# A change to a kernel

A Trainium2 kernel in Tile for eight cores. Each change is traced through the code before it is run; then its result is given, and at the end why.

## The inputs

From the reference program:

~~~python
D_MODEL = 1024
BATCH = 1
SEQ = 256
DEPTH = 2
N_MIXERS = 2
N_A_LAYERS = (DEPTH + 1) // 2
N_B_LAYERS = DEPTH // 2
EPS = 1e-6
D_FF = ((8 * D_MODEL // 3 + 127) // 128) * 128
A_DK = 128
A_DV = 128
A_HEADS = D_MODEL // A_DK
A_CONV = 4
A_CHUNK = 64
B_HD = 64
B_HEADS = D_MODEL // B_HD
B_KV_HEADS = 4
B_WINDOW = 128
B_BLOCK = 128
kernel_name = "hybrid_gdn_swa_sink_macaron"
_drawn_inputs = setup_float32
def setup_float32(seed: int = 0) -> dict:
    key = jax.random.key(0)
    ks = iter(jax.random.split(key, 32))
    f32 = jnp.float32
    nrm = lambda shape, scale: jax.random.normal(next(ks), shape, f32) * scale
    gain = lambda shape: 1.0 + 0.02 * jax.random.normal(next(ks), shape, f32)
    D = D_MODEL
    a_in_cols = 2 * A_HEADS * A_DK + 2 * A_HEADS * A_DV + 2 * A_HEADS
    b_in_cols = (B_HEADS + 2 * B_KV_HEADS) * B_HD
    dt = jnp.exp(jax.random.uniform(next(ks), (N_A_LAYERS, A_HEADS), f32, np.log(1e-3), np.log(1e-1)))
    return {
        "x": jax.random.normal(next(ks), (BATCH, SEQ, D), f32),
        "ffn1_norm": gain((DEPTH, D)),
        "ffn1_w_gu": nrm((DEPTH, D, 2 * D_FF), D ** -0.5),
        "ffn1_w_down": nrm((DEPTH, D_FF, D), D_FF ** -0.5),
        "mix_norm": gain((DEPTH, D)),
        "ffn2_norm": gain((DEPTH, D)),
        "ffn2_w_gu": nrm((DEPTH, D, 2 * D_FF), D ** -0.5),
        "ffn2_w_down": nrm((DEPTH, D_FF, D), D_FF ** -0.5),
        "a_w_in": nrm((N_A_LAYERS, D, a_in_cols), D ** -0.5),
        "a_w_conv": nrm((N_A_LAYERS, A_CONV, 2 * A_HEADS * A_DK + A_HEADS * A_DV), A_CONV ** -0.5),
        "a_A_log": jnp.log(jax.random.uniform(next(ks), (N_A_LAYERS, A_HEADS), f32, 1.0, 16.0)),
        "a_dt_bias": dt + jnp.log(-jnp.expm1(-dt)),
        "a_out_norm": gain((N_A_LAYERS, A_DV)),
        "a_w_out": nrm((N_A_LAYERS, A_HEADS * A_DV, D), (A_HEADS * A_DV) ** -0.5),
        "b_w_in": nrm((N_B_LAYERS, D, b_in_cols), D ** -0.5),
        "b_b_in": nrm((N_B_LAYERS, b_in_cols), 0.02),
        "b_sinks": nrm((N_B_LAYERS, B_HEADS), 1.0),
        "b_w_out": nrm((N_B_LAYERS, B_HEADS * B_HD, D), (B_HEADS * B_HD) ** -0.5),
        "b_b_out": nrm((N_B_LAYERS, D), 0.02),
        "final_norm": gain((D,)),
    }
def setup_float32(seed=0):
    import zlib
    import numpy as np
    out = dict(_drawn_inputs(seed))
    spreads = {}
    factors = {'ffn1_norm': 4.236,
     'mix_norm': 2.841,
     'ffn2_norm': 5.599,
     'a_out_norm': 5.77,
     'b_b_in': 18.434,
     'b_sinks': 28.48,
     'b_b_out': 28.976,
     'final_norm': 8.025}
    for name, (base, spread) in spreads.items():
        noise = np.random.default_rng([zlib.crc32(name.encode()), seed]).standard_normal(out[name].shape)
        drawn = base * np.exp(spread * noise) if base else spread * noise
        out[name] = __import__('jax').numpy.asarray(drawn.astype(out[name].dtype))
    for name, factor in factors.items():
        out[name] = (out[name] * factor).astype(out[name].dtype)
    return out
def setup_inputs():
    return {k: jnp.asarray(v).astype(jnp.bfloat16) for k, v in setup_float32(0).items()}
~~~

## The kernel

This version passes the check below. Parts that the changes do not touch are left out, as marked.

~~~python
import numpy as np
import concourse.bass as bass
import concourse.tile as tile
from concourse import mybir
BF = mybir.dt.bfloat16
F32 = mybir.dt.float32
AF = mybir.ActivationFunctionType
OP = mybir.AluOpType
AX = mybir.AxisListType
G8 = [list(range(8))]
EIGHT = ("core_a", "core_b", "hbm")
NEG = -1.0e30
# ... lines 13 to 25 left out
def _consts():
    i = np.arange(128)
    row, col = i[:, None], i[None, :]
    eye = (row == col).astype(np.float32)
    upper = (row <= col).astype(np.float32)
    def blk(n):
        return (row // n == col // n)
    f = [eye, upper, upper]
    f32 = np.concatenate(f, axis=1).astype(np.float32)
    b = [
        eye,
        0.5 * eye,
        ((row < col) & blk(16)).astype(np.float32),
# ... lines 39 to 48 stand in the diff
    return f32, b16
def kernel(tc, ins, outs):
    nc = tc.nc
    out = outs[0]
    cf_np, cb_np = _consts()
    cf_d = nc.inline_tensor(cf_np, name="constf")
    import ml_dtypes
    cb_d = nc.inline_tensor(cb_np.astype(ml_dtypes.bfloat16), name="constb")
    V, A, T, P, S = nc.vector, nc.scalar, nc.tensor, nc.gpsimd, nc.sync
    with tc.sbuf_pool(name="const", bufs=1) as cp, \
            tc.sbuf_pool(name="work", bufs=2) as wp, \
            tc.psum_pool(name="ps", bufs=2) as pp:
        def ps(tag, shape=(128, 512), dt=F32, bufs=2):
            return pp.tile(list(shape), dt, tag=tag, name=tag, bufs=bufs)
        cnt = [0]
        def sb(shape, dt, name, bufs=2):
            return wp.tile(shape, dt, tag=name, name=name, bufs=bufs)
        pid = nc.sync.partition_id()
        kvo = (pid // 2) * 64
        xin = cp.tile([128, 2, 1024], BF, name="xin")
        cb = cp.tile([128, cb_np.shape[1]], BF, name="cb")
        cf = cp.tile([128, cf_np.shape[1]], F32, name="cf")
        stack = cp.tile([28, 128], BF, name="stack")
        xown = cp.tile([128, 2, 128], BF, name="xown")
        wgu = {(l, f): cp.tile([128, 8, 2, 352], BF, name=f"wgu{l}{f}") for l in range(2) for f in (1, 2)}
        wd = {(l, f): cp.tile([128, 3, 1024], BF, name=f"wd{l}{f}") for l in range(2) for f in (1, 2)}
        wa = cp.tile([128, 8, 514], BF, name="wa")
        wao = cp.tile([128, 1024], BF, name="wao")
        wb = cp.tile([128, 8, 320], BF, name="wb")
        wbo = cp.tile([128, 1024], BF, name="wbo")
        alog = cp.tile([128, 1], BF, name="alog")
        adt = cp.tile([128, 1], BF, name="adt")
        aon = cp.tile([128, 128], BF, name="aon")
        bv = cp.tile([128, 64], BF, name="bv")
        snk = cp.tile([128, 2], BF, name="snk")
        fnw = cp.tile([128, 1024], BF, name="fnw")
        bsrc = ins["b_b_in"][0:1, :]
        gate = [None]
        def ld(out_, in_, eng=None):
            i = (eng or S).dma_start(out=out_, in_=in_)
# ... lines 89 to 100 stand in the diff
        asrc = ins["a_w_in"][0].rearrange("(c p) n -> p c n", p=128)
        def load_wa(s):
            ld(wa[:, :, s * 128:s * 128 + 128], asrc[:, :, bass.ds(pid * 128 + s * 1024, 128)])
        def load_ab():
            with nc.allow_non_contiguous_dma(reason="two gate columns"):
                for s in range(2):
                    ld(wa[:, :, 512 + s:513 + s], asrc[:, :, bass.ds(pid + 4096 + 8 * s, 1)])
        bws = ins["b_w_in"][0].rearrange("(c p) n -> p c n", p=128)
        A.dma_start(out=cb[:, 0:128], in_=cb_d[:, 0:128])
        A.dma_start(out=stack[0:8, :], in_=ins["ffn1_norm"][0:1, :].rearrange("l (c f) -> (l c) f", f=128))
        A.dma_start(out=xin[:, 0, :], in_=ins["x"][0, 0:128, :])
        A.dma_start(out=xin[:, 1, :], in_=ins["x"][0, 128:256, :])
        load_gu(0, 1, 0, 8)
        load_wd(0, 1)
# ... lines 115 to 153 stand in the diff
        def cfs(i):
# ... lines 155 to 161 stand in the diff
        ones8 = cp.tile([8, 128], F32, name="ones8")
        V.memset(ones8[:], 1.0)
        mhalf = cp.tile([128, 4], F32, name="mhalf")
        V.memset(mhalf[:], -0.5)
# ... lines 166 to 169 left out
        tabs = []
        def after(inst, prev):
            tc.add_manual_dep(inst.ins, prev.ins.name, mybir.DependencyInfo(mybir.DependencyClass.NoSync, mybir.DependencyReason.DATA), reason="one table set at a time")
        def act(**kw):
            i = A.activation(**kw)
            tabs.append(i)
            return i
        def preload(func):
# ... lines 178 to 181 left out
            tabs.append(i)
        wt = cp.tile([128, 28], F32, name="wt")
# ... lines 184 to 186 left out
        st_dst = [[cp.tile([8, 128], F32, name=f"rt{s}{h}") for h in range(2)] for s in range(NSUB - 1)]
        x32 = [cp.tile([128, 128], F32, name=f"x32_{h}") for h in range(2)]
        x32w = [cp.tile([128, 128], F32, name=f"x32w_{h}") for h in range(2)]
        for grp in (a2a_dst, ag_dst):
# ... lines 191 to 197 stand in the diff
            def sent():
                gate[0] = cc.last_trigger.ins.name
                for f_ in load_plan(nex[0]):
                    f_()
                nex[0] += 1
            def a2a(src, s, h):
                sem = sems.pop(0)
                n = cc.remote_dma_broadcast_einops(a2a_dst[s][h][:], src[:], remote_sem=sem, rearrange="R p S t -> S p R t")
                cc.wait_inc(sem, n, acquire=[a2a_dst[s][h][:]])
                sent()
            def ag(src, s, h):
                sem = sems.pop(0)
                n = cc.remote_dma_broadcast_einops(ag_dst[s][h][:], src[:], remote_sem=sem, repeat="R p t -> S p R t")
# ... lines 211 to 213 left out
            def ag_stat(src, s, h):
                sem = sems.pop(0)
                n = cc.remote_dma_broadcast_einops(st_dst[s][h][:], src[:], remote_sem=sem, repeat="R p t -> S (R p) t")
                cc.wait_inc(sem, n, acquire=[st_dst[s][h][:]])
                sent()
# ... lines 219 to 223 left out
            for h in range(2):
                ss = sb([128, 1], F32, "ss0")
                junk = sb([128, 1024], BF, "src")
                A.activation(out=junk[:], in_=xin[:, h, :], func=AF.Square, accum_out=ss[:])
                m = sb([128, 1], F32, "rsm")
                V.tensor_scalar(out=m[:], in0=ss[:], scalar1=1.0 / 1024, scalar2=1e-6, op0=OP.mult, op1=OP.add)
                rs[h] = sb([128, 1], F32, "rsr")
                P.tensor_tensor(out=rs[h][:], in0=m[:], in1=mhalf[:, 0:1], op=OP.pow)
                t = sb([128, 8, 128], BF, "xT0")
                for q in range(2):
                    pt = ps("d", (128, 1024), BF)
                    for c in range(4):
                        T.transpose(pt[:, c * 128:(c + 1) * 128], xin[:, h, (4 * q + c) * 128:(4 * q + c + 1) * 128], eye)
                    V.tensor_tensor(out=t[:, 4 * q:4 * q + 4, :], in0=pt[:, 0:512].rearrange("p (c t) -> p c t", c=4),
# ... lines 238 to 244 stand in the diff
                if part == 0:
                    pt = ps("t", (128, 1024), BF)
                    for h in range(2):
                        T.transpose(pt[:, h * 128:(h + 1) * 128], xown[:, h, :], eye)
                    for h in range(2):
                        V.tensor_copy(out=x32[h][:], in_=pt[:, h * 128:(h + 1) * 128])
                        V.tensor_scalar(out=x32w[h][:], in0=x32[h][:], scalar1=wt[:, 8:9], scalar2=None, op0=OP.mult)
            def stat_col(s, h):
                pc = ps("c", bufs=1)
                T.matmul(pc[:, 0:1], lhsT=st_dst[s][h][:], rhs=ones8[:, 0:1], start=True, stop=True)
                m = sb([128, 1], F32, "rsm")
                V.tensor_scalar(out=m[:], in0=pc[:, 0:1], scalar1=1.0 / 1024, scalar2=1e-6, op0=OP.mult, op1=OP.add)
                rs[h] = sb([128, 1], F32, "rsr")
                P.tensor_tensor(out=rs[h][:], in0=m[:], in1=mhalf[:, 0:1], op=OP.pow)
            def rr_row(h):
                pc = ps("c", bufs=1)
                T.matmul(pc[:, 0:128], lhsT=rs[h][:].to_broadcast([128, 128]), rhs=eyef, start=True, stop=True)
# ... lines 262 to 271 stand in the diff
                stat = None
                if s > 0:
                    xT[h] = ag_dst[s - 1][h]
                pg = pg_next.pop() if s == 0 and h == 1 else ps("gu", bufs=3)
                pa, pb = ps("gu", bufs=3), ps("t" if s == 0 and h == 0 else "gu", bufs=2 if s == 0 and h == 0 else 3)
                parts = ((pa, 0, 256), (pb, 256, 352))
                sg = sb([128, 352], F32, "sg")
                hh = sb([128, 352], BF, "hh")
                hT = sb([128, 3, 128], BF, "hT")
                ph = ps("t", (128, 1024), BF)
                def g_mm(c):
                    T.matmul(pg[:, 0:352], lhsT=xT[h][:, c, :], rhs=w[:, c, 0, :], start=c == 0, stop=c == 7)
                def u_mm(c, i):
                    p_, c0, c1 = parts[i]
                    T.matmul(p_[:, 0:c1 - c0], lhsT=xT[h][:, c, :], rhs=w[:, c, 1, c0:c1], start=c == 0, stop=c == 7)
                def silu():
                    act(out=sg[:], in_=pg[:, 0:352], func=AF.Silu, scale=rs[h][:])
# ... lines 289 to 294 stand in the diff
                            g_mm(c)
                    silu()
                    if h == 0:
                        pg1 = ps("gu", bufs=3)
# ... lines 299 to 383 stand in the diff
                V.tensor_scalar(out=neA[:, 0:1], in0=neA[:, 1:2], scalar1=-1.0, scalar2=None, op0=OP.mult)
# ... lines 385 to 391 stand in the diff
                    for c in range(8):
                        T.matmul(dst, lhsT=wa[:, c, i * 128:(i + 1) * 128], rhs=x_[:, c, :], start=c == 0, stop=c == 7)
                    pq[i] = dst
                proj(1, ps("gu", bufs=3)[:, 0:128])
                stat_col(0, h)
                hrs = sb([128, 1], F32, "hrs")
                V.tensor_scalar(out=hrs[:], in0=rs[h][:], scalar1=0.5, scalar2=None, op0=OP.mult)
                pab = ps("t")
# ... lines 400 to 402 left out
                pq02 = ps("gu", bufs=3)
# ... lines 404 to 408 left out
                qkv = sb([128, 3, 128], BF, "qkv")
# ... lines 410 to 447 left out
                rqk = sb([128, 2], F32, "rqk")
                qkn = sb([128, 4, 128], BF, "qkn")
                qkT = sb([128, 4, 128], BF, "qkT")
                def l2(i):
                    c_ = slice(i, i + 1)
                    V.scalar_tensor_tensor(out=jk[:, i, :], in0=qkv[:, i, :], scalar=1.0, in1=qkv[:, i, :], op0=OP.mult, op1=OP.mult, accum_out=ssq[:, c_])
                    V.tensor_scalar(out=ssq[:, c_], in0=ssq[:, c_], scalar1=1e-6, scalar2=None, op0=OP.add)
                    P.tensor_tensor(out=rqk[:, c_], in0=ssq[:, c_], in1=mhalf[:, 0:1], op=OP.pow)
                    V.tensor_scalar(out=qkn[:, i, :], in0=qkv[:, i, :], scalar1=rqk[:, c_], scalar2=None, op0=OP.mult)
# ... lines 457 to 467 left out
                DD = sb([128, 2, 128], F32, "DD")
# ... lines 469 to 475 left out
                else:
                    eG = sb([128, 1], F32, "eG")
                    act(out=eG[:], in_=Gc[:], func=AF.Exp)
                    eGs = sb([128, 1], F32, "eGs")
                    V.tensor_scalar(out=eGs[:], in0=eG[:], scalar1=128.0 ** -0.5, scalar2=None, op0=OP.mult)
                pt2 = ps("t", (128, 1024), BF)
                T.transpose(pt2[:, 128:256], qkn[:, 1, :], eye)
                T.transpose(pt2[:, 256:384], qkn[:, 2, :], eye)
                V.tensor_copy(out=qkT[:, 1:3, :].rearrange("p a b -> p (a b)"), in_=pt2[:, 128:384])
                yield
                qT, kT, kbT = qkT[:, 0, :], qkT[:, 1, :], qkT[:, 2, :]
                pk = ps("t")
                T.matmul(pk[:, 0:128], lhsT=kbT, rhs=kT, start=True, stop=True)
                T.matmul(pk[:, 128:256], lhsT=kT, rhs=kbT, start=True, stop=True)
                NN = sb([128, 2, 128], BF, "NN")
# ... lines 491 to 561 stand in the diff
                    V.tensor_scalar(out=kdec[:], in0=qkn[:, 1, :], scalar1=kd[:], scalar2=None, op0=OP.mult)
                    r_ap = qkv[:, 2, :]
                else:
                    pks = ps("t")
                    T.matmul(pks[:, 0:128], lhsT=kT, rhs=Sst[:], start=True, stop=True)
# ... lines 567 to 569 left out
                    V.scalar_tensor_tensor(out=r_[:], in0=pks[:, 0:128], scalar=neG[:], in1=qkv[:, 2, :], op0=OP.mult, op1=OP.add)
# ... lines 571 to 577 left out
                po = ps("gu", bufs=3)
                if h == 1:
                    T.matmul(po[:, 0:128], lhsT=qkT[:, 3, :], rhs=Sst[:], start=True, stop=False)
                T.matmul(po[:, 0:128], lhsT=AqT[:], rhs=vn[:], start=h == 0, stop=True)
                if h == 0:
                    pS = ps("t")
                    T.matmul(pS[:, 0:128], lhsT=kdec[:], rhs=vn[:], start=True, stop=True)
                    A.activation(out=Sst[:], in_=pS[:, 0:128], func=AF.Copy)
                sso = sb([128, 1], F32, "sso")
                A.activation(out=jk[:, 0, :], in_=po[:, 0:128], func=AF.Square, accum_out=sso[:])
                ro = sb([128, 1], F32, "ro")
# ... lines 589 to 596 stand in the diff
                pt3 = ps("t", (128, 1024), BF)
                T.transpose(pt3[:, 0:128], og[:], eye)
                ogT = sb([128, 128], BF, "ogT")
                V.tensor_copy(out=ogT[:], in_=pt3[:, 0:128])
# ... lines 601 to 617 stand in the diff
            def swa(h):
                x_ = xT[h] = ag_dst[3][h]
                pq = ps("gu", bufs=3)
                for i in range(2):
                    for c in range(8):
                        T.matmul(pq[:, i * 128:(i + 1) * 128], lhsT=wb[:, c, i * 128:(i + 1) * 128], rhs=x_[:, c, :], start=c == 0, stop=c == 7)
# ... lines 624 to 626 left out
                pv = ps("gu", bufs=3)
# ... lines 628 to 643 left out
                psc = [ps("gu", bufs=3), ps("d")]
                for hd in range(2):
                    b0 = 64 * hd
                    for bi, (blk, msk) in enumerate(blocks):
                        o_ = psc[hd][:, bi * 128:bi * 128 + 128]
# ... lines 649 to 665 left out
                pn = sb([128, 2, 256], BF, "pn")
# ... lines 667 to 670 left out
                for hd in range(2):
                    for bi in range(len(blocks)):
                        o_ = hd * nk + bi * 128
# ... lines 674 to 678 left out
                for hd in range(2):
                    for bi, (blk, _m) in enumerate(blocks):
                        o_ = hd * nk + bi * 128
                        T.matmul(po[64 * hd:64 * hd + 64, 0:128], lhsT=vts[blk][:], rhs=pT[:, o_:o_ + 128],
                                 start=bi == 0, stop=bi == len(blocks) - 1)
                oT = sb([128, 128], BF, "oT")
                V.tensor_copy(out=oT[:], in_=po[:, 0:128])
                yield
                out_proj(wbo, oT, 4, h)
            def final(h):
# ... lines 689 to 694 stand in the diff
                ag(xs, 5, h)
            def final2(h):
                g = ag_dst[5][h][:].rearrange("p a b -> p (a b)")
                sf = sb([128, 2], F32, "sf")
                junk = sb([128, 1024], BF, "src")
                A.activation(out=junk[:, 0:512], in_=g[:, 0:512], func=AF.Square, accum_out=sf[:, 0:1])
                V.scalar_tensor_tensor(out=junk[:, 512:1024], in0=g[:, 512:1024], scalar=1.0, in1=g[:, 512:1024],
                                       op0=OP.mult, op1=OP.mult, accum_out=sf[:, 1:2])
                st = sb([128, 1], F32, "st2")
                V.tensor_tensor(out=st[:], in0=sf[:, 0:1], in1=sf[:, 1:2], op=OP.add)
                m = sb([128, 1], F32, "rsm")
                V.tensor_scalar(out=m[:], in0=st[:], scalar1=1.0 / 1024, scalar2=1e-6, op0=OP.mult, op1=OP.add)
                rf = sb([128, 1], F32, "rf")
                P.tensor_tensor(out=rf[:], in0=m[:], in1=mhalf[:, 0:1], op=OP.pow)
                ot = sb([128, 1024], BF, "ot")
                V.scalar_tensor_tensor(out=ot[:], in0=g, scalar=rf[:], in1=fnw[:], op0=OP.mult, op1=OP.mult)
                S.dma_start(out=out[0, h * 128:(h + 1) * 128, :], in_=ot[:])
            prev = None
# ... lines 713 to 720 stand in the diff
            def run_mix(s, fn, setup, pre, lag, gap):
                nonlocal prev
                g = [fn(0), fn(1)]
                n = [0, 0]
                done = [False, False]
                todo = []
                def step(h):
                    done[h] = next(g[h], "end") == "end"
                    n[h] += 1
# ... lines 730 to 749 stand in the diff
            run_ffn(0, 0, 1)
            run_mix(1, gdn, gdn_setup, 3, 7, 4)
            preload(AF.Silu)
            run_ffn(2, 0, 2)
            run_ffn(3, 1, 1)
            run_mix(4, swa, swa_setup, 1, 3, 2)
# ... lines 756 to 760 stand in the diff
~~~

## The check

Each version is built for the chip and then run in the instruction-level simulator with its race detector on. The run must end, and the outputs must be finite and agree with the reference within bounds. A version can fail by a data race, a semaphore race, a deadlock, NaN or inf, wrong values, a read of memory that it has not written, or a refusal by the build. The simulator fills memory that was never written with NaN and refuses most reads of bytes that still belong to an earlier tile. Tile gives a tile its slot at its first write; tiles of one tag take their slots in the order in which the code first writes them, while other ready work may be reordered; a deadlock over slots is found when the kernel is built.

## Change 1, to the kernel above

~~~diff
--- before.py
+++ after.py
@@ -39,10 +39,11 @@
         ((row > col) & blk(16)).astype(np.float32),
     ]
     for n in (16, 32, 64):
-        off = blk(2 * n) & ~blk(n)
-        b.append(((row > col) & off).astype(np.float32))
+        b.append(-((row < col) & blk(2 * n) & ~blk(n)).astype(np.float32))
     b.append(np.where(row <= col, 0.0, NEG))
     b.append(np.where(row > col, 0.0, -NEG))
+    b.append(blk(16).astype(np.float32))
+    b.append((row % 16 == np.arange(16)[None, :]).astype(np.float32))
     b.append(np.where(col > row, 0.0, NEG))
     b.append(np.where(col <= row, 0.0, NEG))
     b16 = np.concatenate(b, axis=1).astype(np.float32)
@@ -89,12 +90,13 @@
             if gate[0] is not None:
                 tc.add_manual_dep(i.ins, gate[0], mybir.DependencyInfo(mybir.DependencyClass.Sync, mybir.DependencyReason.DATA), reason="order loads behind a send")
             return i
+        def load_gu_part(l, f, i):
+            src = ins[f"ffn{f}_w_gu"][l].rearrange("(c p) (two f) -> p c two f", p=128, two=2)
+            two, c = i // 2, 4 * (i % 2)
+            ld(wgu[l, f][:, c:c + 4, two, :], src[:, c:c + 4, two, bass.ds(pid * 352, 352)])
         def load_gu(l, f, c0, c1):
-            src = ins[f"ffn{f}_w_gu"][l].rearrange("(c p) (two f) -> p c two f", p=128, two=2)
-            for two in range(2):
-                for c in range(c0, c1, 4):
-                    n = min(4, c1 - c)
-                    ld(wgu[l, f][:, c:c + n, two, :], src[:, c:c + n, two, bass.ds(pid * 352, 352)])
+            for i in range(4):
+                load_gu_part(l, f, i)
         def load_wd(l, f):
             ld(wd[l, f][:, 0:2, :], ins[f"ffn{f}_w_down"][l, 0:256, :].rearrange("(k p) n -> p k n", p=128))
             ld(wd[l, f][:96, 2, :], ins[f"ffn{f}_w_down"][l, 256:352, :])
@@ -115,39 +117,37 @@
         ld(stack[8:10, :], ins["mix_norm"][:, :])
         ld(xown[:], ins["x"][0].rearrange("(h p) f -> p h f", p=128)[:, :, bass.ds(pid * 128, 128)])
         ld(cb[:, 128:256], cb_d[:, 128:256])
+        load_wa(1)
         ld(stack[10:12, :], ins["ffn2_norm"][:, :])
-        ld(stack[12:13, :], ins["ffn1_norm"][1:2, bass.ds(pid * 128, 128)])
-        ld(stack[13:14, :], ins["b_b_out"][0:1, :])
-        ld(stack[14:26, :], ins["a_w_conv"][0].rearrange("j (s f) -> (j s) f", s=3)[:, bass.ds(pid * 128, 128)])
-        ld(stack[26:27, :], bsrc[:, bass.ds(pid * 128, 128)])
-        ld(stack[27:28, 0:64], bsrc[:, bass.ds(kvo + 1024, 64)])
-        ld(stack[27:28, 64:128], bsrc[:, bass.ds(kvo + 1024, 64)])
-        load_wa(1)
+        ld(stack[12:24, :], ins["a_w_conv"][0].rearrange("j (s f) -> (j s) f", s=3)[:, bass.ds(pid * 128, 128)])
+        load_wa(0)
+        def small():
+            ld(stack[24:25, :], ins["ffn1_norm"][1:2, bass.ds(pid * 128, 128)])
+            ld(stack[25:26, :], ins["b_b_out"][0:1, :])
+            ld(stack[26:27, :], bsrc[:, bass.ds(pid * 128, 128)])
+            ld(stack[27:28, 0:64], bsrc[:, bass.ds(kvo + 1024, 64)])
+            ld(stack[27:28, 64:128], bsrc[:, bass.ds(kvo + 1024, 64)])
         def load_plan(n):
             plan = {
-                0: [lambda: ld(alog[:], ins["a_A_log"][0:1, :].to_broadcast([128, 1])),
-                    lambda: ld(adt[:], ins["a_dt_bias"][0:1, :].to_broadcast([128, 1])),
-                    load_ab, lambda: ld(cf[:], cf_d[:]), lambda: load_wa(0)],
-                1: [lambda: ld(cb[:, 256:1152], cb_d[:, 256:1152]), lambda: load_wa(2)],
+                0: [lambda: load_wa(2), lambda: ld(alog[:], ins["a_A_log"][0:1, :].to_broadcast([128, 1])),
+                    lambda: ld(adt[:], ins["a_dt_bias"][0:1, :].to_broadcast([128, 1])), load_ab],
+                1: [lambda: ld(cf[:], cf_d[:]), lambda: ld(cb[:, 256:1296], cb_d[:, 256:1296])],
                 2: [lambda: load_wa(3), lambda: ld(aon[:], ins["a_out_norm"][0:1, :].to_broadcast([128, 128]))],
-                3: [lambda: ld(wao[:], ins["a_w_out"][0]), lambda: load_gu(0, 2, 0, 8), lambda: load_wd(0, 2),
-                    lambda: load_gu(1, 1, 0, 8), lambda: ld(wb[:, :, 0:128], bws[:, :, bass.ds(pid * 128, 128)])],
-                4: [lambda: ld(wd[1, 1][:, 0, :], ins["ffn1_w_down"][1, 0:128, :])],
-                5: [lambda: ld(wd[1, 1][:, 1, :], ins["ffn1_w_down"][1, 128:256, :])],
-                6: [lambda: ld(wd[1, 1][:96, 2, :], ins["ffn1_w_down"][1, 256:352, :])],
-                7: [lambda: ld(wbo[:], ins["b_w_out"][0])],
-                8: [lambda: ld(wb[:, :, 128:192], bws[:, :, bass.ds(kvo + 1024, 64)])],
-                9: [lambda: ld(wb[:, :, 256:320], bws[:, :, bass.ds(kvo + 1280, 64)])],
-                10: [lambda: ld(bv[:], bsrc[:, bass.ds(kvo + 1280, 64)].to_broadcast([128, 64])),
+                3: [lambda: ld(wao[:], ins["a_w_out"][0]), lambda: load_gu(0, 2, 0, 8), lambda: load_wd(0, 2), small, lambda: load_wd(1, 1)],
+                8: [lambda: ld(wb[:, :, 0:128], bws[:, :, bass.ds(pid * 128, 128)])],
+                9: [lambda: ld(wb[:, :, 128:192], bws[:, :, bass.ds(kvo + 1024, 64)]),
+                    lambda: ld(wb[:, :, 256:320], bws[:, :, bass.ds(kvo + 1280, 64)])],
+                10: [lambda: ld(wbo[:], ins["b_w_out"][0])],
+                11: [lambda: ld(bv[:], bsrc[:, bass.ds(kvo + 1280, 64)].to_broadcast([128, 64])),
                      lambda: ld(snk[:], ins["b_sinks"][0:1, :].to_broadcast([128, 2])),
-                     lambda: ld(cb[:, 1152:1408], cb_d[:, 1152:1408])],
-                15: [lambda: ld(wd[1, 2][:, 0, :], ins["ffn2_w_down"][1, 0:128, :])],
-                16: [lambda: ld(wd[1, 2][:, 1, :], ins["ffn2_w_down"][1, 128:256, :])],
-                17: [lambda: ld(wd[1, 2][:96, 2, :], ins["ffn2_w_down"][1, 256:352, :])],
-                18: [lambda: ld(fnw[:], ins["final_norm"].rearrange("(o n) -> o n", o=1).to_broadcast([128, 1024]))],
+                     lambda: ld(cb[:, 1296:1552], cb_d[:, 1296:1552])],
+                15: [lambda: load_gu_part(1, 2, 3), lambda: load_wd(1, 2),
+                     lambda: ld(fnw[:], ins["final_norm"].rearrange("(o n) -> o n", o=1).to_broadcast([128, 1024]))],
             }
             for i in range(4):
-                plan[11 + i] = [lambda i=i: load_gu(1, 2, 2 * i, 2 * i + 2)]
+                plan[4 + i] = [lambda i=i: load_gu_part(1, 1, i)]
+                if i < 3:
+                    plan[12 + i] = [lambda i=i: load_gu_part(1, 2, i)]
             return plan.get(n, [])
         def cbs(i):
             return cb[:, 128 * i:128 * i + 128]
@@ -155,7 +155,8 @@
             return cf[:, 128 * i:128 * i + 128]
         eye, eyeh, dU, dL = (cbs(i) for i in range(4))
         offm = [cbs(4 + i) for i in range(3)]
-        mskU, mskL, mprev, mcur = (cbs(i) for i in range(7, 11))
+        bm, e16 = cbs(9), cb[:, 1280:1296]
+        mprev, mcur = cb[:, 1296:1424], cb[:, 1424:1552]
         eyef, upf = (cfs(i) for i in range(2))
         onesb = cp.tile([128, 1], BF, name="onesb")
         V.memset(onesb[:], 1.0)
@@ -191,7 +192,7 @@
             for s_ in range(3):
                 grp.append(grp[s_])
         shared = [t[:] for grp in (a2a_dst, ag_dst, st_dst) for pr_ in grp for t in pr_]
-        WCOL = [8, 10, 12, 9, 11]
+        WCOL = [8, 10, 24, 9, 11]
         with tc.collective(replica_groups=G8, shared_outs=shared, sems=6 * NSUB - 2) as cc:
             sems = list(cc.sems)
             nex = [0]
@@ -238,7 +239,7 @@
                                     in1=wt[:, 4 * q:4 * q + 4].unsqueeze(2).to_broadcast([128, 4, 128]), op=OP.mult)
                 xT[h] = t
             def late_small(part):
-                n0, n1 = ((8, 10), (10, 28))[part]
+                n0, n1 = ((8, 10), (10, 24), (24, 28))[part]
                 tp2 = ps("t", (128, 1024), BF)
                 T.transpose(tp2[:, 0:n1], stack[0:n1, :], eye[0:n1, 0:n1])
                 V.tensor_copy(out=wt[:, n0:n1], in_=tp2[:, n0:n1])
@@ -262,10 +263,25 @@
                 rr = sb([128, 128], F32, "rr")
                 A.activation(out=rr[:], in_=pc[:, 0:128], func=AF.Copy)
                 return rr
-            def evac(src, pd, q):
+            def down(h, s, mm, n_k, ffn):
+                src = sb([128, 8, 128], BF, "src")
                 sf = src[:].rearrange("p a b -> p (a b)")
-                A.activation(out=sf[:, q * 512:q * 512 + 256], in_=pd[:, 0:256], func=AF.Copy)
-                V.tensor_copy(out=sf[:, q * 512 + 256:q * 512 + 512], in_=pd[:, 256:512])
+                for i, (tag, c0, c1) in enumerate((("d", 0, 4), ("d", 4, 6), ("t", 6, 8))):
+                    pd = ps(tag)
+                    w_ = (c1 - c0) * 128
+                    for k in range(n_k):
+                        mm(pd, c0, c1, k)
+                    if i == 0 or (ffn and i == 2):
+                        tabs.append(A.activation(out=sf[:, c0 * 128:c1 * 128], in_=pd[:, 0:w_], func=AF.Copy))
+                    else:
+                        V.tensor_copy(out=sf[:, c0 * 128:c1 * 128], in_=pd[:, 0:w_])
+                    if i == 0:
+                        yield
+                a2a(src, s, h)
+            pend = {}
+            def run_pend():
+                for h in list(pend):
+                    pend.pop(h)()
             pg_next = []
             def ffn_half(s, l, f, h, last, reduce_other):
                 w, d = wgu[l, f], wd[l, f]
@@ -289,6 +305,9 @@
                 def mul(i):
                     p_, c0, c1 = parts[i]
                     V.scalar_tensor_tensor(out=hh[:, c0:c1], in0=p_[:, 0:c1 - c0], scalar=rs[h][:], in1=sg[:, c0:c1], op0=OP.mult, op1=OP.mult)
+                if s == 2 and h == 0:
+                    late_small(2)
+                run_pend()
                 if s == 0:
                     if h == 0:
                         for c in range(8):
@@ -299,85 +318,75 @@
                         for c in range(8):
                             T.matmul(pg1[:, 0:352], lhsT=xT[1][:, c, :], rhs=w[:, c, 0, :], start=c == 0, stop=c == 7)
                         pg_next.append(pg1)
-                    for i in range(2):
-                        for c in range(8):
-                            u_mm(c, i)
-                        if i == 0:
-                            mul(0)
-                            if h == 1:
-                                late_small(0)
-                                stat = reduce_other()
                 else:
                     for c in range(8):
-                        if c == 4 and s > 0:
+                        if c == 4:
                             stat_col(s - 1, h)
                         g_mm(c)
                     silu()
+                for i in range(2):
                     for c in range(8):
-                        u_mm(c, 0)
-                    mul(0)
-                    stat = reduce_other()
-                    for c in range(8):
-                        u_mm(c, 1)
+                        u_mm(c, i)
+                    mul(i)
+                if s == 0 and h == 1:
+                    late_small(0)
+                red = reduce_other()
+                next(red, None)
                 for k in range(2):
                     T.transpose(ph[:, k * 128:k * 128 + 128], hh[:, k * 128:k * 128 + 128], eye)
-                V.tensor_copy(out=hT[:, 0:2, :].rearrange("p a b -> p (a b)"), in_=ph[:, 0:256])
-                mul(1)
-                ph2 = ps("c", (128, 1024), BF, 1)
+                A.activation(out=hT[:, 0:2, :].rearrange("p a b -> p (a b)"), in_=ph[:, 0:256], func=AF.Copy)
+                next(red, None)
+                ph2 = ps("gu", (128, 1024), BF, 3)
                 T.transpose(ph2[0:96, 0:128], hh[:, 256:352], eye)
-                A.activation(out=hT[0:96, 2, :], in_=ph2[0:96, 0:128], func=AF.Copy)
-                if s == 0 and h == 1:
-                    late_small(1)
-                if stat:
-                    stat()
-                src = sb([128, 8, 128], BF, "src")
-                for q in range(2):
-                    pd = ps("d")
-                    for k in range(3):
-                        n = 128 if k < 2 else 96
-                        if last:
-                            T.matmul(pd[:], lhsT=hT[0:n, k, :], rhs=d[0:n, k, q * 512:(q + 1) * 512],
-                                     start=k == 0, stop=k == 2)
-                            continue
-                        for c in range(4):
-                            c_ = q * 4 + c
-                            T.matmul(pd[:, c * 128:(c + 1) * 128], lhsT=d[0:n, k, c_ * 128:(c_ + 1) * 128], rhs=hT[0:n, k, :],
-                                     start=k == 0 and c == 0, stop=k == 2 and c == 3, skip_group_check=True)
-                    evac(src, pd, q)
-                a2a(src, s, h)
+                V.tensor_copy(out=hT[0:96, 2, :], in_=ph2[0:96, 0:128])
+                next(red, None)
+                def mm(pd, c0, c1, k):
+                    n = 128 if k < 2 else 96
+                    if last:
+                        T.matmul(pd[:, 0:(c1 - c0) * 128], lhsT=hT[0:n, k, :], rhs=d[0:n, k, c0 * 128:c1 * 128], start=k == 0, stop=k == 2)
+                        return
+                    for c in range(c0, c1):
+                        o_ = (c - c0) * 128
+                        T.matmul(pd[:, o_:o_ + 128], lhsT=d[0:n, k, c * 128:(c + 1) * 128], rhs=hT[0:n, k, :],
+                                 start=k == 0 and c == c0, stop=k == 2 and c == c1 - 1, skip_group_check=True)
+                for _ in down(h, s, mm, 3, True):
+                    for _ in red:
+                        pass
             def gamma(s, h, ident):
                 pr = ps("t")
                 for r in range(8):
+                    if r == 4:
+                        yield
                     T.matmul(pr[:, 0:128], lhsT=ident, rhs=a2a_dst[s][h][:, r, :], start=r == 0, stop=r == 7)
                 wc = wt[:, WCOL[s]:WCOL[s] + 1]
                 xs = sb([128, 128], BF, "xs")
-                if s == 3:
-                    V.scalar_tensor_tensor(out=xs[:], in0=pr[:, 0:128], scalar=wc, in1=x32w[h][:], op0=OP.mult, op1=OP.add)
-                else:
-                    V.scalar_tensor_tensor(out=xs[:], in0=pr[:, 0:128], scalar=wc, in1=x32w[h][:], op0=OP.mult, op1=OP.add)
+                V.scalar_tensor_tensor(out=xs[:], in0=pr[:, 0:128], scalar=wc, in1=x32w[h][:], op0=OP.mult, op1=OP.add)
                 ag(xs, s, h)
+                yield
                 V.tensor_tensor(out=x32[h][:], in0=pr[:, 0:128], in1=x32[h][:], op=OP.add)
                 sq = sb([128, 128], BF, "sq")
                 A.activation(out=sq[:], in_=x32[h][:], func=AF.Square)
-                def stat():
-                    pst = ps("c", bufs=1)
-                    T.matmul(pst[0:1, 0:128], lhsT=onesb[:], rhs=sq[:], start=True, stop=True)
-                    st = sb([1, 128], F32, "st")
-                    V.tensor_copy(out=st[:], in_=pst[0:1, 0:128])
-                    ag_stat(st, s, h)
+                yield
+                pst = ps("c", bufs=1)
+                T.matmul(pst[0:1, 0:128], lhsT=onesb[:], rhs=sq[:], start=True, stop=True)
+                st = sb([1, 128], F32, "st")
+                V.tensor_copy(out=st[:], in_=pst[0:1, 0:128])
+                ag_stat(st, s, h)
+                def prepare():
                     if s == 3:
-                        V.tensor_scalar(out=x32[h][:], in0=x32[h][:], scalar1=wt[:, 13:14], scalar2=None, op0=OP.add)
+                        V.tensor_scalar(out=x32[h][:], in0=x32[h][:], scalar1=wt[:, 25:26], scalar2=None, op0=OP.add)
                     if s < 4:
                         V.tensor_scalar(out=x32w[h][:], in0=x32[h][:], scalar1=wt[:, WCOL[s + 1]:WCOL[s + 1] + 1], scalar2=None, op0=OP.mult)
-                return stat
+                pend[h] = prepare
             diag = cp.tile([128, 12, 128], BF, name="diag")
             neA = cp.tile([128, 2], F32, name="neA")
             dtc = cp.tile([128, 1], F32, name="dtc")
             Sst = cp.tile([128, 128], BF, name="Sst")
             def gdn_setup():
+                late_small(1)
                 for j in range(4):
                     for i in range(3):
-                        V.tensor_scalar(out=diag[:, 3 * j + i, :], in0=eye, scalar1=wt[:, 14 + 3 * j + i:15 + 3 * j + i], scalar2=0.5, op0=OP.mult, op1=OP.mult)
+                        V.tensor_scalar(out=diag[:, 3 * j + i, :], in0=eye, scalar1=wt[:, 12 + 3 * j + i:13 + 3 * j + i], scalar2=0.5, op0=OP.mult, op1=OP.mult)
                 preload(AF.Exp)
                 i = act(out=neA[:, 1:2], in_=alog[:], func=AF.Exp)
                 after(i, tabs[0])
@@ -385,7 +394,7 @@
                 V.tensor_copy(out=dtc[:], in_=adt[:])
             def gdn(h):
                 def sb(shape, dt, name, bufs=None):
-                    return wp.tile(shape, dt, tag=name + str(h), name=name, bufs=bufs or (2 if name in ("QQ", "ZZ", "y") else 1))
+                    return wp.tile(shape, dt, tag=name + str(h), name=name, bufs=bufs or (2 if name in ("QQ", "ZZ", "Zc", "y") else 1))
                 x_ = xT[h] = ag_dst[0][h]
                 pq = {}
                 def proj(i, dst):
@@ -491,71 +500,81 @@
                 V.tensor_tensor(out=NN[:], in0=pk[:, 0:256].rearrange("p (a b) -> p a b", a=2), in1=DD[:], op=OP.mult)
                 QQ = sb([128, 2, 128], BF, "QQ")
                 V.tensor_tensor(out=QQ[:].rearrange("p a b -> p (a b)"), in0=NN[:].rearrange("p a b -> p (a b)"), in1=cb[:, 256:512], op=OP.mult)
-                ZZ = sb([128, 2, 128], BF, "ZZ")
-                V.tensor_tensor(out=ZZ[:], in0=eye.unsqueeze(1).to_broadcast([128, 2, 128]), in1=QQ[:], op=OP.subtract)
-                yield
-                offL = []
-                for i in range(3):
-                    o_ = sb([128, 128], BF, f"oL{i}")
-                    P.tensor_tensor(out=o_[:], in0=NN[:, 1, :], in1=offm[i], op=OP.mult)
-                    offL.append(o_)
+                yield
+                def q_norm():
+                    l2(0)
+                    if h == 1:
+                        V.tensor_scalar(out=qkn[:, 3, :], in0=qkv[:, 0, :], scalar1=rqk[:, 0:1], scalar2=eGs[:], op0=OP.mult, op1=OP.mult)
+                def q_transpose():
+                    pt5 = ps("t", (128, 1024), BF)
+                    T.transpose(pt5[:, 0:128], qkn[:, 0, :], eye)
+                    if h == 1:
+                        T.transpose(pt5[:, 128:256], qkn[:, 3, :], eye)
+                        V.tensor_copy(out=qkT[:, 3, :], in_=pt5[:, 128:256])
+                    V.tensor_copy(out=qT, in_=pt5[:, 0:128])
+                def q_k():
+                    pqk = ps("d")
+                    T.matmul(pqk[:, 0:128], lhsT=kT, rhs=qT, start=True, stop=True)
+                    AqT = sb([128, 128], BF, "AqT")
+                    V.scalar_tensor_tensor(out=AqT[:], in0=pqk[:, 0:128], scalar=128.0 ** -0.5, in1=DD[:, 0, :], op0=OP.mult, op1=OP.mult)
+                    got["AqT"] = AqT
+                def z_gate():
+                    pz = ps("d")
+                    for c in range(8):
+                        T.matmul(pz[:, 0:128], lhsT=x_[:, c, :], rhs=wa[:, c, 384:512], start=c == 0, stop=c == 7)
+                    zg = sb([128, 128], F32, "zg")
+                    act(out=zg[:], in_=pz[:, 0:128], func=AF.Tanh, scale=hrs[:])
+                    zgn = sb([128, 128], F32, "zgn")
+                    V.scalar_tensor_tensor(out=zgn[:], in0=zg[:], scalar=1.0, in1=pz[:, 0:128], op0=OP.add, op1=OP.mult)
+                    zgs = sb([128, 128], F32, "zgs")
+                    V.scalar_tensor_tensor(out=zgs[:], in0=zgn[:], scalar=hrs[:], in1=aon[:], op0=OP.mult, op1=OP.mult)
+                    got["zgs"] = zgs
+                got = {}
+                between = [q_norm, None, q_transpose, q_k, z_gate]
+                Zc = None
                 for lev in range(4):
                     pn, pn2 = ps("t"), ps("gu", bufs=3)
-                    Q, QT, Z, ZT = QQ[:, 0, :], QQ[:, 1, :], ZZ[:, 0, :], ZZ[:, 1, :]
-                    if lev > 0:
-                        T.matmul(pn2[:, 0:128], lhsT=QT, rhs=Z, start=True, stop=True)
-                        T.matmul(pn2[:, 128:256], lhsT=Z, rhs=QT, start=True, stop=True)
+                    Q, QT = QQ[:, 0, :], QQ[:, 1, :]
                     if lev < 3:
                         T.matmul(pn[:, 0:128], lhsT=QT, rhs=Q, start=True, stop=True)
                         T.matmul(pn[:, 128:256], lhsT=Q, rhs=QT, start=True, stop=True)
+                    T.matmul(pn2[:, 0:16], lhsT=QT, rhs=Zc[:, 0, :] if lev else e16, start=True, stop=True)
+                    T.matmul(pn2[:, 16:32], lhsT=Q, rhs=Zc[:, 1, :] if lev else e16, start=True, stop=True)
+                    if lev < 3:
                         QQ = sb([128, 2, 128], BF, "QQ")
                         A.activation(out=QQ[:], in_=pn[:, 0:256].rearrange("p (a b) -> p a b", a=2), func=AF.Copy)
-                    if lev > 0:
-                        Z2 = sb([128, 2, 128], BF, "ZZ")
-                        V.tensor_tensor(out=Z2[:], in0=pn2[:, 0:256].rearrange("p (a b) -> p a b", a=2), in1=ZZ[:], op=OP.add)
-                        ZZ = Z2
+                    Z2 = sb([128, 2, 16], BF, "Zc")
+                    pv_ = pn2[:, 0:32].rearrange("p (a b) -> p a b", a=2)
+                    if lev == 0:
+                        V.tensor_tensor(out=Z2[:], in0=e16.unsqueeze(1).to_broadcast([128, 2, 16]), in1=pv_, op=OP.subtract)
+                    else:
+                        V.tensor_tensor(out=Z2[:], in0=pv_, in1=Zc[:], op=OP.add)
+                    Zc = Z2
                     yield
-                    if lev == 0:
-                        l2(0)
-                        if h == 1:
-                            V.tensor_scalar(out=qkn[:, 3, :], in0=qkv[:, 0, :], scalar1=rqk[:, 0:1], scalar2=eGs[:], op0=OP.mult, op1=OP.mult)
-                    if lev == 1:
-                        pt5 = ps("t", (128, 1024), BF)
-                        T.transpose(pt5[:, 0:128], qkn[:, 0, :], eye)
-                        V.tensor_copy(out=qT, in_=pt5[:, 0:128])
-                        if h == 1:
-                            T.transpose(pt5[:, 128:256], qkn[:, 3, :], eye)
-                            A.activation(out=qkT[:, 3, :], in_=pt5[:, 128:256], func=AF.Copy)
-                    if lev == 2:
-                        pqk = ps("d")
-                        T.matmul(pqk[:, 0:128], lhsT=kT, rhs=qT, start=True, stop=True)
-                        AqT = sb([128, 128], BF, "AqT")
-                        V.scalar_tensor_tensor(out=AqT[:], in0=pqk[:, 0:128], scalar=128.0 ** -0.5, in1=DD[:, 0, :], op0=OP.mult, op1=OP.mult)
+                    if between[lev]:
+                        between[lev]()
+                ZZ = sb([128, 2, 128], BF, "ZZ")
+                for i in range(2):
+                    V.tensor_tensor(out=ZZ[:, i, :].rearrange("p (b j) -> p b j", b=8), in0=Zc[:, i, :].unsqueeze(1).to_broadcast([128, 8, 16]),
+                                    in1=bm.rearrange("p (b j) -> p b j", b=8), op=OP.mult)
                 for m in range(3):
                     pn, pn2 = ps("t"), ps("gu", bufs=3)
                     Z, ZT = ZZ[:, 0, :], ZZ[:, 1, :]
-                    T.matmul(pn[:, 0:128], lhsT=offL[m][:], rhs=Z, start=True, stop=True)
+                    nz = 256 if m < 2 else 128
+                    T.matmul(pn[:, 0:128], lhsT=NN[:, 1, :], rhs=Z, start=True, stop=True)
+                    T.matmul(pn2[:, 0:nz], lhsT=eye, rhs=ZZ[:].rearrange("p a b -> p (a b)")[:, 0:nz], start=True, stop=False, skip_group_check=True)
                     T1 = sb([128, 128], BF, "T1")
-                    A.activation(out=T1[:], in_=pn[:, 0:128], func=AF.Copy)
+                    V.tensor_tensor(out=T1[:], in0=pn[:, 0:128], in1=offm[m], op=OP.mult)
                     yield
-                    nz = 256 if m < 2 else 128
-                    T.matmul(pn2[:, 0:128], lhsT=ZT, rhs=T1[:], start=True, stop=True)
+                    T.matmul(pn2[:, 0:128], lhsT=ZT, rhs=T1[:], start=False, stop=m == 2, skip_group_check=True)
                     if m < 2:
-                        T.matmul(pn2[:, 128:256], lhsT=T1[:], rhs=ZT, start=True, stop=True)
-                    Z2 = sb([128, 2, 128], BF, "ZZ")
-                    V.tensor_tensor(out=Z2[:].rearrange("p a b -> p (a b)")[:, 0:nz], in0=ZZ[:].rearrange("p a b -> p (a b)")[:, 0:nz],
-                                    in1=pn2[:, 0:nz], op=OP.subtract)
-                    ZZ = Z2
+                        T.matmul(pn2[:, 128:256], lhsT=T1[:], rhs=ZT, start=False, stop=True, skip_group_check=True)
+                    ZZ = sb([128, 2, 128], BF, "ZZ")
+                    A.activation(out=ZZ[:].rearrange("p a b -> p (a b)")[:, 0:nz], in_=pn2[:, 0:nz], func=AF.Copy)
                     yield
                     if m == 0:
-                        pz = ps("d")
-                        for c in range(8):
-                            T.matmul(pz[:, 0:128], lhsT=x_[:, c, :], rhs=wa[:, c, 384:512], start=c == 0, stop=c == 7)
-                        zg = sb([128, 128], F32, "zg")
-                        act(out=zg[:], in_=pz[:, 0:128], func=AF.Tanh, scale=hrs[:])
-                        zgn = sb([128, 128], F32, "zgn")
-                        V.scalar_tensor_tensor(out=zgn[:], in0=zg[:], scalar=1.0, in1=pz[:, 0:128], op0=OP.add, op1=OP.mult)
-                        P.tensor_tensor(out=zgn[:], in0=zgn[:], in1=aon[:], op=OP.mult)
+                        z_gate()
+                AqT, zgs = got["AqT"], got["zgs"]
                 Z = ZZ[:, 0, :]
                 if h == 0:
                     kdec = sb([128, 128], BF, "kdec")
@@ -589,8 +608,6 @@
                 V.tensor_scalar(out=ro[:], in0=sso[:], scalar1=1.0 / 128, scalar2=1e-6, op0=OP.mult, op1=OP.add)
                 ro2 = sb([128, 1], F32, "ro2")
                 P.tensor_tensor(out=ro2[:], in0=ro[:], in1=mhalf[:, 0:1], op=OP.pow)
-                zgs = sb([128, 128], F32, "zgs")
-                V.tensor_scalar(out=zgs[:], in0=zgn[:], scalar1=hrs[:], scalar2=None, op0=OP.mult)
                 yield
                 og = sb([128, 128], BF, "og")
                 V.scalar_tensor_tensor(out=og[:], in0=po[:, 0:128], scalar=ro2[:], in1=zgs[:], op0=OP.mult, op1=OP.mult)
@@ -601,17 +618,16 @@
                 yield
                 out_proj(wao, ogT, 1, h)
             def out_proj(wo, oT, s, h):
-                src = sb([128, 8, 128], BF, "src")
-                for q in range(2):
-                    pd = ps("d")
-                    for c in range(4):
-                        k = q * 4 + c
-                        T.matmul(pd[:, c * 128:(c + 1) * 128], lhsT=wo[:, k * 128:(k + 1) * 128], rhs=oT[:], start=True, stop=True)
-                    evac(src, pd, q)
-                a2a(src, s, h)
+                def mm(pd, c0, c1, k):
+                    for c in range(c0, c1):
+                        o_ = (c - c0) * 128
+                        T.matmul(pd[:, o_:o_ + 128], lhsT=wo[:, c * 128:(c + 1) * 128], rhs=oT[:], start=True, stop=True)
+                for _ in down(h, s, mm, 1, False):
+                    pass
             snkf = cp.tile([128, 2], F32, name="snkf")
             kTs, vts = [], []
             def swa_setup():
+                run_pend()
                 preload(AF.Exp)
                 V.tensor_copy(out=wb[:, :, 192:256], in_=wb[:, :, 128:192])
                 V.tensor_scalar(out=snkf[:], in0=snk[:], scalar1=8.0, scalar2=None, op0=OP.mult)
@@ -689,6 +705,8 @@
                 pr = ps("t")
                 T.matmul(pr[:, 0:128], lhsT=x32[h][:], rhs=eyef, start=True, stop=False)
                 for r in range(8):
+                    if r == 4:
+                        yield
                     T.matmul(pr[:, 0:128], lhsT=eyeh, rhs=a2a_dst[5][h][:, r, :], start=False, stop=r == 7)
                 xs = sb([128, 128], BF, "xs")
                 V.tensor_copy(out=xs[:], in_=pr[:, 0:128])
@@ -713,8 +731,8 @@
             def run_ffn(s, l, f, last=False):
                 nonlocal prev
                 def red1():
-                    return prev() if prev else None
-                with tc.manual_schedule(engines={mybir.EngineType.PE, mybir.EngineType.Pool}):
+                    return prev() if prev else iter(())
+                with tc.manual_schedule(engines={mybir.EngineType.PE, mybir.EngineType.Pool, mybir.EngineType.DVE, mybir.EngineType.Activation}):
                     ffn_half(s, l, f, 0, last, red1)
                     ffn_half(s, l, f, 1, last, lambda: final(0) if last else gamma(s, 0, eyeh))
                 prev = (lambda: final(1)) if last else (lambda: gamma(s, 1, eyeh))
@@ -730,20 +748,26 @@
                     for t_ in list(todo):
                         if t_[0] == h and (n[h] >= t_[1] or done[h]):
                             todo.remove(t_)
-                            more = t_[2]()
-                            if more:
-                                if done[h]:
-                                    more()
-                                else:
-                                    todo.append((h, n[h] + 2, more))
+                            if len(t_) == 3:
+                                run(h, *t_[2:])
+                            else:
+                                next(t_[2], None)
+                def run(h, parts):
+                    for _ in range(3):
+                        next(parts)
+                    if done[h]:
+                        next(parts, None)
+                    else:
+                        todo.append((h, n[h] + 1, parts, 1))
                 with tc.manual_schedule(engines={mybir.EngineType.PE, mybir.EngineType.Pool}):
                     setup()
-                    todo.append((0, pre, prev))
+                    run_pend()
+                    todo.append((0, pre, prev()))
                     while not (done[0] and done[1]):
                         if not done[0]:
                             step(0)
                             if done[0]:
-                                todo.append((1, n[1] + gap, lambda: gamma(s, 0, eye)))
+                                todo.append((1, n[1] + gap, gamma(s, 0, eye)))
                         if (n[0] >= lag or done[0]) and not done[1]:
                             step(1)
                 prev = lambda: gamma(s, 1, eye)
@@ -756,5 +780,6 @@
             preload(AF.Silu)
             run_ffn(5, 1, 2, True)
             final2(0)
-            prev()
+            for _ in prev():
+                pass
             final2(1)
~~~

### Trace

1. The diff, hunk by hunk.
- `_consts`: three merge masks become negated upper ones; `blk(16)` and a 16-column `e16` are added.
- Loaders: `load_gu_part`, `stack` rows renumbered, `small`, a new `load_plan`.
- Views: `bm`, `e16`, `mprev`, `mcur`; `mskU`, `mskL` are dropped. `WCOL` and `late_small` get three parts.
- `down` replaces `evac` (tags "d", "d", "t"); `pend` and `run_pend` are new; `ffn_half` is reordered; `ph2` moves from "c" to "gu".
- `gamma` and `final` become generators.
- `gdn`: 16-column series `Zc`, masks applied after the matmul, PSUM accumulation of Z.
- `run_ffn` puts four engines under manual order; `run_mix` drives generators.

2. Constants. Blocks 0 to 8 fill columns 0:1152, `blk(16)` 1152:1280, `e16` 1280:1296, then the two window masks to 1552. `cbs(9)`, `cb[:, 1280:1296]`, 1296:1424 and 1424:1552 match. In `-((row < col) & ...).astype(...)` the cast binds before the minus, so no boolean is negated. Loads 0:128, 128:256, 256:1296 and 1296:1552 cover the width. The removed names `mskU` and `mskL` have no use in a printed line; the lines around `DD` are left out.

3. Do `stack` rows and `wt` columns agree? Rows 12:24 hold the conv weights, 24 `ffn1_norm`, 25 `b_b_out`; 26 and 27 keep their place. `diag` reads `12 + 3 * j + i`, `WCOL[2]` is 24, the bias column is 25. `late_small(0)` and `(1)` transpose rows 0:10 and 0:24, loaded at the start. `late_small(2)` at s=2 reads rows 24:28, loaded by `small` in plan 3.

4. Plan numbers are counted in calls of `sent()`, which `ag` makes only at s=5. Stage 0: a2a 0, stat 1, a2a 2. Stage 1 takes plan numbers 3 to 6, stage 2 7 to 10, stage 3 11 to 14. `cf` and `cb` come at 1 and `wa(3)`, `aon` at 2, all before `gdn`; `wgu[0,2]` at 3, before stage 2; `wgu[1,1]` at 4 to 7 and `wd[1,1]` at 3, before stage 3; `wb`, `wbo`, `bv`, masks by 11, before stage 4; `wgu[1,2]`, `wd[1,2]`, `fnw` by 15. `load_gu_part` with i=0..3 gives (two, c) = (0,0), (0,4), (1,0), (1,4), the whole tile. Each gated load follows its trigger in code and its consumers come later, so no cycle arises from `gate`.

5. Can `x32w` be stale when `gamma` reads it? After gamma(0,0), `pend[0]` runs in `run_mix` behind `setup()`, which calls `late_small(1)` and so writes column 10. gamma(0,1) leaves `pend[1]`; it runs at the head of `ffn_half(2, h=0)`, before gamma(1,1) in the same call. gamma(1,0) leaves `pend[0]` with column 24, run there too, after `late_small(2)`. Stage 3's gamma(3,0) leaves the bias add; `swa_setup` runs it first. gamma(3,1)'s runs at the head of `ffn_half(5, h=0)`, ahead of gamma(4,1). No entry is overwritten unrun. The statistic still precedes the bias add, since `prepare` comes after `ag_stat`.

6. Generator driving. `gamma` yields at r=4, after `ag`, and after `sq`: three, and `run` calls `next(parts)` three times without a default, so no StopIteration. The last part goes through `next(t_[2], None)` one step later, or at once if `done[h]`. For gdn, pre=3 puts the statistic at step 4 and head 1 starts at 7; for swa, 1, 2 and 3. In `ffn_half` three nexts plus the loop over `down` finish it. `final` has one yield; the second `next` sends and ends. `for _ in prev()` drains final(1). Send counts remain 34, equal to `6 * NSUB - 2` with the six stages driven.

7. Slots under the four-engine order. Stage 0, h=0: "gu" is written pg, pg1, pa, ph2; `silu` reads pg before ph2. "t": pb, ph, then the `down` tile, pb being read by `mul(1)` first. Stage 0, h=1: `late_small(0)` uses two "t" tiles and finishes with both; then pr and ph are live together, which is two; ph's read by ACT and pr's last reads (`x32` add) come before the third `down` tile. "gu": pg1, pa, pb, then ph2 after pg1's read. Stage 2 onward: pg, pa, pb, ph2, again at most three. "d": two tiles, both copied out. "c": `stat_col`, then `pst`, one after the other. Code order never needs a slot whose last reader stands later.

8. Series. With `lhsT=QT`, the product is Q·Zc; level 0 gives e16 − Q·e16, levels 1 to 3 add Q², Q⁴, Q⁸ terms. Block-diagonal Z times `e16` packs each 16-block, and multiplying by `bm` restores it. The second half uses `lhsT=Q` for the transpose. Two start matmuls in one bank write disjoint columns and neither accumulates, so a cleared bit costs nothing.

9. Is masking after the product equal? Z is zero outside n-blocks. For (i,k) in the upper off block, only j in k's block contributes, and those NN entries are exactly the off ones. So T1 = −(off)ᵀZ as before with a sign, and Z·T1 is added. The identity matmul starts `pn2[:, 0:nz]`; later ones use start=False over the same columns, hence they add. The Trainium skill says one first_mm clears the whole bank and later ones add where bits are set, which is this use. For m=2, nz=128 and only that half is written and read.

10. `pn2` now stays live across one yield. Each head holds one "gu" at that point; the other head's printed steps need one or two, which fits three. The early projection lines are partly left out, so their exact peak is not visible; by lag 7 head 1 runs well behind.

11. Operands. Each new DVE operation has at most one PSUM input; Pool gets none. `q_norm`, `q_transpose`, `q_k` run at levels 0, 2, 3, and `z_gate` after m=0, so `got` holds both names when read. `zgs` is the same product in another order. SBUF changes little: `cb` gains 288 bytes, the `oL` tiles go.

12. Remote buffers alias three stages apart. A peer's a2a for stage 3 needs every core's ag of stage 2, which follows this core's gamma of stages 0 to 2 on the in-order PE, so the old bytes have been read.

13. Weighing: no fault found. The riskiest new access is the reading of `pn2` accumulated over an identity, opened by `start=True` on `[:, 0:nz]`; next is the slot held over a yield, bounded by one per head. The forecast is a pass, with the remaining doubt on the left-out lines.

Verdict before the run: it passes the check (chance of passing: 82 in 100).

### Result

The version passed the check.

## Why change 1 passed

A near version read memory that it had not written, or went out of bounds:

~~~text
concourse.bass_interp.WorkerFailure: Worker process crashed during simulation: 1 (exit code 1), 2 (exit code 1), 3 (exit code 1), 4 (exit code 1), 5 (exit code 1), 7 (exit code 1)
Worker 1 raised RuntimeError: Attempt to read data for sbuf tensor wt_155 (id: 34) accessed memory that's uninitialized
(The other workers' errors are in this exception's `raised`, and on stderr.)
~~~

From that version to this one:

~~~diff
--- before.py
+++ after.py
@@ -306,4 +306,6 @@
                     p_, c0, c1 = parts[i]
                     V.scalar_tensor_tensor(out=hh[:, c0:c1], in0=p_[:, 0:c1 - c0], scalar=rs[h][:], in1=sg[:, c0:c1], op0=OP.mult, op1=OP.mult)
+                if s == 2 and h == 0:
+                    late_small(2)
                 run_pend()
                 if s == 0:
@@ -329,6 +331,4 @@
                 if s == 0 and h == 1:
                     late_small(0)
-                if s == 2 and h == 0:
-                    late_small(2)
                 red = reduce_other()
                 next(red, None)
@@ -749,12 +749,15 @@
                         if t_[0] == h and (n[h] >= t_[1] or done[h]):
                             todo.remove(t_)
-                            run(h, t_[2])
+                            if len(t_) == 3:
+                                run(h, *t_[2:])
+                            else:
+                                next(t_[2], None)
                 def run(h, parts):
-                    piece = next(parts, "end")
-                    if piece != "end":
-                        if done[h]:
-                            run(h, parts)
-                        else:
-                            todo.append((h, n[h] + 1, parts))
+                    for _ in range(3):
+                        next(parts)
+                    if done[h]:
+                        next(parts, None)
+                    else:
+                        todo.append((h, n[h] + 1, parts, 1))
                 with tc.manual_schedule(engines={mybir.EngineType.PE, mybir.EngineType.Pool}):
                     setup()
~~~

The easiest place to break was the deferred `x32w` update. `gamma(1, 0, eye)` leaves `pend[0]`, and that closure multiplies by `wt[:, WCOL[s + 1]:WCOL[s + 1] + 1]`. With s=1 this is column 24, because `WCOL = [8, 10, 24, 9, 11]`. `late_small(2)` alone fills that column, since its range is `(24, 28)`.

The passing version puts `if s == 2 and h == 0: late_small(2)` directly ahead of `run_pend()` in `ffn_half`. The near version had it after both `mul` calls, so `run_pend()` came first. Tile takes dependencies from the order in which the code writes accesses, so a read traced before any write has nothing to wait for. The message says that a read of `wt_155` met uninitialized memory. It names no column, but between the two places of `late_small(2)` the code reads `wt` only in `prepare`, and of the two closures run there only the one left by `gamma(1, 0, eye)` reads an unwritten column, 24.

`pend[1]`, run at the same call, needs only column 10, which `late_small(1)` wrote in `gdn_setup`. The bytes below `wt` are ready too: `small` loads `stack` rows 24 to 27 in plan 3, long before stage 2.

The other difference, `run` taking three pieces of `gamma` at once, changes when pieces are issued and does not write `wt`. The rule on unwritten memory comes from the check and the message. A chip was not run.

The trace in hindsight. The forecast was right. Step 5 decided it: "run there too, after `late_small(2)`" is the exact order that the near version lacked.

Steps 1 and 3 are each false in a detail. Step 1 says that "`WCOL` and `late_small` get three parts"; only `late_small` does, while `WCOL` stays a list of five columns with one entry changed from 12 to 24. Step 3 says "`late_small(2)` at s=2 reads rows 24:28"; it transposes `stack[0:n1, :]` with n1 = 28, so rows 0 to 27, and copies out only columns 24:28. All 28 rows are loaded by then, so the conclusion stands.

Recounted and correct: the 34 sends, the 288 extra bytes of `cb`, the three yields of `gamma`, and the "gu" and "t" counts of the feed-forward stages.

Step 10 rested on left-out lines for the other head's "gu" tiles; the build's success settles that no slot deadlock arises there. Step 12 argues `a2a_dst` only and leaves the reuse of `ag_dst` unargued; the clean run settles it for the simulator.

To carry over. When an update is deferred into a closure and the table it reads is filled in several parts, find for each stage which column the closure reads and check that the part writing it is issued before the point where the closure is run.
